# A change to a kernel

A Trainium2 kernel in Tile. Each change is traced through the code before it is run; then its result is given, and at the end why.

## The inputs

From the reference program:

~~~python
D_MODEL = 1024
BATCH = 1
SEQ = 512
DEPTH = 1
CHUNK = 64
Q_BLOCK = 128
N_MEM = 256
HEAD_DIM = 64
A_HEADS = 4
A_QK_DIM = HEAD_DIM
A_V_DIM = 2 * HEAD_DIM
B_HEADS = 8
B_DIM = HEAD_DIM
B_LEFT_CHUNKS = 8
B_BAND = B_LEFT_CHUNKS + 1
REL_CLIP = 128
C_HEADS = 4
C_DIM = 128
D_FF = 2816
ROPE_THETA = 10000.0
EPS = 1e-6
NEG = -1e30
N_BRANCH = 3
A_Q = A_HEADS * 2 * A_QK_DIM
A_V = A_HEADS * A_V_DIM
B_W = B_HEADS * B_DIM
C_W = C_HEADS * C_DIM
BRANCH_W = 512
IN_COLS = 2 * A_Q + A_V + 3 * B_W + C_W
kernel_name = "hybrid_streaming_diff_chunk_mem_layer"
_first_inputs = setup_inputs
_narrow_inputs = setup_inputs
~~~

The reference program's inputs, by name, type and shape:

~~~text
x: float32 [1, 512, 1024]
mem: float32 [1, 256, 1024]
ffn1_norm: float32 [1, 1024]
ffn1_wg: float32 [1, 1024, 2816]
ffn1_wu: float32 [1, 1024, 2816]
ffn1_wd: float32 [1, 2816, 1024]
mix_norm: float32 [1, 1024]
w_in: float32 [1, 1024, 3584]
a_q_norm: float32 [1, 64]
a_k_norm: float32 [1, 64]
a_lambda: float32 [1, 4, 64]
a_sub_norm: float32 [1, 128]
b_q_norm: float32 [1, 64]
b_k_norm: float32 [1, 64]
b_rel_bias: float32 [1, 8, 257]
mem_norm: float32 [1, 1024]
w_mem_kv: float32 [1, 1024, 1024]
c_q_norm: float32 [1, 128]
c_k_norm: float32 [1, 128]
w_gate: float32 [1, 1024, 3072]
b_gate: float32 [1, 3072]
w_branch: float32 [1, 3, 512, 1024]
w_out: float32 [1, 1024, 1024]
ffn2_norm: float32 [1, 1024]
ffn2_wg: float32 [1, 1024, 2816]
ffn2_wu: float32 [1, 1024, 2816]
ffn2_wd: float32 [1, 2816, 1024]
final_norm: float32 [1, 1024]
~~~

## The kernel

This version passes the check below. Parts that the changes do not touch are left out, as marked.

~~~python
import math
from contextlib import ExitStack
import numpy as np
import concourse.bass as bass
import concourse.tile as tile
from concourse import mybir
from concourse.masks import make_identity
from concourse._compat import with_exitstack
F32 = mybir.dt.float32
F32R = mybir.dt.float32r
AF = mybir.ActivationFunctionType
ALU = mybir.AluOpType
AX = mybir.AxisListType
PSUM = bass.MemoryType.PSUM
P = 128
D = 1024
S = 512
NT = S // P
ND = D // P
DFF = 2816
NF = DFF // P
NM = 256
NMT = NM // P
EPS = 1e-6
NEG = -1e30
AHEAD = 600
PLAN_C0 = "p2 c.qt p2 c.sc p2 f4 c.sc2 p3 f2 c.qt f2 c.pt f4 c.pv"
PLAN_C = "c.sc f1 p2 u.ot c.ot p2 u.pt c.sc2 p2 u.qt p3 c.qt f1 u.sc f1 c.pt f1 u.pv f1 c.pv"
PLAN_A = "c.sc p2 c.ot c.sc2 p3 u.pt p2 u.qt u.ot p2 c.pt f2 u.sc f1 u.pv c.pv f3"
PLAN_B = "p5 u.pt p2 u.qt u.ot p2 f1 u.sc f1 u.pv f4"
PLAN_END = "p2 u.ot p1 u.pt p1 u.qt f1 u.sc f1 u.pv"
WARM = 32
LAMBDA_INIT = 0.8 - 0.6 * math.exp(-0.3 * 0)
C_SCALE = 128 ** -0.5
@with_exitstack
def layer_kernel(ctx: ExitStack, tc: tile.TileContext, a: dict, out: bass.AP):
    nc = tc.nc
    base = ctx.enter_context(tc.tile_pool(name="base", bufs=1))
    pp = ctx.enter_context(tc.tile_pool(name="pp", bufs=1, space=PSUM, reuse_waits="tile"))
    BANKS = {"s": 2, "g": 2, "p": 1, "o": 1, "t": 2}
    def f32(ap):
        return ap.bitcast(F32)
    def bank(tag):
        return pp.tile([P, 512], F32, tag=tag, name="ps_" + tag, bufs=BANKS[tag])
    turn = [0]
    def pair():
        tags = (("s", "s"), ("g", "g"), ("p", "o"))[turn[0] % 3]
        turn[0] += 1
        return [bank(t) for t in tags]
    def buf4k(name):
        return base.tile([P, 1024], F32, tag="raw", name=name, bufs=5)
    def split(raw, hi, lo, engine=None):
        nc.scalar.copy(out=hi, in_=raw)
        (engine or nc.vector).tensor_tensor(out=lo, in0=raw, in1=f32(hi), op=ALU.subtract)
    norm_pool = [None]
    def scratch(name):
        if isinstance(norm_pool[0], list):
            parts = norm_pool[0]
            parts.append(parts.pop(0))
            return parts[-1]
        pool, tag, bufs = norm_pool[0]
        return pool.tile([P, 1024], F32, tag=tag, name=name, bufs=bufs)
    def load(src, n):
        raw = buf4k("wraw")[:, :n]
        dst = raw
        if len(src.shape) == 3:
            dst = raw.rearrange("p (a b) -> p a b", a=src.shape[1])
        nc.sync.dma_start(out=dst, in_=src)
        return raw
    def weight(src, n, pool=None, tags=("whi", "wlo"), bufs=4, raw=None, engine=None):
        if raw is None:
            raw = load(src, n)
        hi, lo = ((pool or base).tile([P, 1024], F32R, tag=t, name=t, bufs=bufs)[:, :n] for t in tags)
        split(raw, hi, lo, engine)
        return hi, lo
    def mm3(ps, st, mv, first, last):
        nc.tensor.matmul(ps, lhsT=st[0], rhs=mv[0], start=first, stop=False)
        nc.tensor.matmul(ps, lhsT=st[0], rhs=mv[1], start=False, stop=False)
        return nc.tensor.matmul(ps, lhsT=st[1], rhs=mv[0], start=False, stop=last)
    def tiny(name, n=8, bufs=4):
        return base.tile([P, 8], F32, tag="y_" + name, name=name, bufs=bufs)[:, :n]
    def rsqrt(ms, who=""):
        n = ms.shape[-1]
        rs = tiny("rs" + who, n)
        nc.gpsimd.tensor_tensor(out=rs, in0=ms, in1=mhalf[:, :n], op=ALU.pow)
        return rs
    def rsqrt_mean(ss, n, inv, who):
        ms = tiny("ms" + who, n)
        nc.vector.tensor_scalar(out=ms, in0=ss, scalar1=inv, scalar2=EPS, op0=ALU.mult, op1=ALU.add)
        return rsqrt(ms, who)
    def load_gain(name):
        g = scratch("gain")
        nc.sync.dma_start(out=g, in_=a[name].partition_broadcast(P))
        return g[:, :512], g[:, 512:]
    def square_half(src, dump, ss):
        nc.scalar.activation(out=dump, in_=src, func=AF.Square, scale=1.0 / 32.0, accum_out=ss)
    def norm_half(xn, src, rs, gain, dh):
        d = slice(dh * 512, dh * 512 + 512)
        nc.vector.scalar_tensor_tensor(out=xn[:, d], in0=src[:, d], scalar=rs, in1=gain[dh],
                                       op0=ALU.mult, op1=ALU.mult)
    def transpose_half(xn, hh, hl, t, dh):
        ps = bank("t")
        for k in range(4):
            c = (dh * 4 + k) * P
            nc.tensor.transpose(ps[:, k * P:(k + 1) * P], xn[:, c:c + P], ident)
        cols = slice(t * P, (t + 1) * P)
        split(ps.rearrange("p (k t) -> p k t", k=4), hh[:, dh * 4:dh * 4 + 4, cols], hl[:, dh * 4:dh * 4 + 4, cols])
    def norm_T(src, ss, gain, h, t):
        ms = tiny("ms", 1)
        nc.vector.tensor_scalar(out=ms, in0=ss[:, 0:1], scalar1=EPS, scalar2=ss[:, 1:2], op0=ALU.add, op1=ALU.add)
        rs = rsqrt(ms)
        xn = scratch("xn")
        for dh in range(2):
            norm_half(xn, src, rs, gain, dh)
            transpose_half(xn, h[0], h[1], t, dh)
    def rows_T(src, gain, h, t):
        ss = tiny("ss", 2)
        dump = scratch("sq")
        for dh in range(2):
            d = slice(dh * 512, dh * 512 + 512)
            square_half(src[:, d], dump[:, d], ss[:, dh:dh + 1])
        norm_T(src, ss, gain, h, t)
    def new_hT():
        hh = base.tile([P, ND, S], F32R, tag="hh", name="hh")
        hl = base.tile([P, ND, S], F32R, tag="hl", name="hl")
        return hh, hl
    memp = tc.tile_pool(name="memp", bufs=1, reuse_waits="tile")
    mem_pool = memp.__enter__()
    norm_pool[0] = (mem_pool, "norm", 3)
    x_dram = nc.dram_tensor("x_mid", (S, D), F32, kind="Internal").ap()
    x_sb = base.tile([P, NT, D], F32, tag="xy", name="x_sb")
    x_v = a["x"].rearrange("(t p) d -> p t d", p=P)
    w1_raw = []
    for t in range(NT):
        nc.sync.dma_start(out=x_sb[:, t, :], in_=x_v[:, t, :])
        if t == 0:
# ... lines 137 to 139 left out
    ident = base.tile([P, P], F32, name="ident")
    make_identity(nc, ident)
    identr = base.tile([P, P], F32R, name="identr")
    nc.vector.tensor_copy(out=identr, in_=ident)
    mhalf = base.tile([P, 8], F32, name="mhalf")
    nc.vector.memset(mhalf, -0.5)
    warm = bank("s")
    for _ in range(WARM):
        nc.tensor.transpose(warm[:, 0:P], ident, ident)
    def add_product(x_sb, stat, nk, w, scale, after=None, rest_tags=None, after_half=None):
        chunks = [(k, min(2, nk - k)) for k in range(0, nk, 2)]
        ntail = 3
        sss = {}
        for dh in range(2):
            d = slice(dh * 512, dh * 512 + 512)
            acc = pair() + pair()
            def chunk(c, *where):
                k0, n = c
                src = w[k0 * P:(k0 + n) * P, d].rearrange("(k p) d -> p k d", p=P)
                return weight(src, n * 512, *where)
            def mms(t, c, wc):
                k0, n = c
                for k in range(n):
                    mm3(acc[t], stat(k0 + k, t), (wc[0][:, k * 512:k * 512 + 512], wc[1][:, k * 512:k * 512 + 512]),
                        k0 + k == 0, k0 + k == nk - 1)
            for c in chunks[:-ntail]:
                wc = chunk(c)
                for t in range(NT):
                    mms(t, c, wc)
            where = [(base, rest_tags, 2)] * 2 + [()] if rest_tags else [()] * ntail
            rest = [(c, chunk(c, *wh)) for c, wh in zip(chunks[-ntail:], where)]
            for t in range(NT):
                for c, wc in rest:
                    mms(t, c, wc)
                nc.vector.scalar_tensor_tensor(out=x_sb[:, t, d], in0=acc[t], scalar=scale, in1=x_sb[:, t, d],
                                               op0=ALU.mult, op1=ALU.add)
                if after:
                    if dh == 0:
                        sss[t] = tiny("sst", 2)
                    square_half(x_sb[:, t, d], acc[t], sss[t][:, dh:dh + 1])
                    if dh == 1:
                        after(t, sss[t])
                    elif after_half:
                        after_half(t)
    def ffn(pre, x_sb, h, after, between=None, raws=None, after_half=None):
        w1 = a[pre + "_w1"]
        wd = a[pre + "_wd"]
        hh, hl = h
        nf = NF // 2
        with tc.tile_pool(name=pre, bufs=1, reuse_waits="tile") as fp:
            for half in range(2):
                f0 = half * nf
                gt = []
                def up_mm(ps, w, c0, c1):
                    for k in range(ND):
                        o = slice(k * P, (k + 1) * P)
                        mm3(ps[:, c0:c1], (w[0][:, o], w[1][:, o]), (hh[:, k, c0:c1], hl[:, k, c0:c1]),
                            k == 0, k == ND - 1)
                def finish(ps_g, ps_u):
                    sg = fp.tile([P, S], F32, tag="sg", name="sg", bufs=2)
                    nc.scalar.activation(out=sg, in_=ps_g, func=AF.Silu)
                    pr = fp.tile([P, S], F32, tag="pr", name="pr", bufs=2)
                    nc.vector.tensor_tensor(out=pr, in0=sg, in1=ps_u, op=ALU.mult)
                    gh = fp.tile([P, S], F32R, tag="gh", name="gh", bufs=nf)
                    gl = fp.tile([P, S], F32R, tag="gl", name="gl", bufs=nf)
                    split(pr, gh, gl)
                    gt.append((gh, gl))
                ft = 0
                while ft < nf:
                    group = 2 if half == 0 and ft == 0 else 1
                    ws, pss = [], []
                    for i in range(group):
                        if raws and half == 0 and ft + i == 0:
                            ws.append([weight(None, 1024, raw=r, engine=nc.gpsimd) for r in raws])
                        else:
                            ws.append([weight(w1[f0 + ft + i, j], 1024) for j in range(2)])
                        pss.append(pair())
                    for c0, c1 in [(0, 256), (256, 512)] if group == 2 else [(0, 512)]:
                        for i in range(group):
                            for j in range(2):
                                up_mm(pss[i][j], ws[i][j], c0, c1)
                    for i in range(group):
                        finish(*pss[i])
                    ft += group
                def stat(k, t):
                    return tuple(g[:, t * P:(t + 1) * P] for g in gt[k])
                add_product(x_sb, stat, nf, wd[f0 * P:(f0 + nf) * P, :], 0.5, after if half else None,
                            after_half=after_half if half else None)
                if half == 0 and between:
                    between()
    mT = [mem_pool.tile([P, ND, NM], F32R, name=n) for n in ("mh", "ml")]
    def mem_rows():
        gain = load_gain("mem_norm")
        for t in range(NMT):
            mt = scratch("mt")
            nc.sync.dma_start(out=mt, in_=a["mem"][t * P:(t + 1) * P, :])
            rows_T(mt, gain, mT, t)
    h1 = new_hT()
    for t in range(NT):
        rows_T(x_sb[:, t, :], gain1, h1, t)
    mix_in = {}
    def row_mix(t, ss):
        if t == 0:
            mix_in["g"] = load_gain("mix_norm")
            mix_in["h"] = new_hT()
        norm_T(x_sb[:, t, :], ss, mix_in["g"], mix_in["h"], t)
        nc.sync.dma_start(out=x_dram[t * P:(t + 1) * P, :], in_=x_sb[:, t, :])
    ffn("ffn1", x_sb, h1, row_mix, between=mem_rows, raws=w1_raw)
    h2 = mix_in["h"]
    def heads(ap, n):
        return ap.rearrange("p (h d) -> p h d", h=n)
    def rows_product(acc, actT, w, c0, **where):
        for c in range(4):
            wc = weight(w[c * 256:(c + 1) * 256, c0:c0 + 512].rearrange("(k p) n -> p k n", p=P), 1024, **where)
            for t, ps in enumerate(acc):
                for j in range(2):
                    k, o = 2 * c + j, slice(j * 512, j * 512 + 512)
                    mm3(ps, tuple(m[:, k, t * P:(t + 1) * P] for m in actT), (wc[0][:, o], wc[1][:, o]),
                        k == 0, k == ND - 1)
        return acc
    def head_norm(src, dst, sq):
        nh, hd = src.shape[1], src.shape[2]
        nc.scalar.activation(out=sq, in_=src, func=AF.Square)
        ss = tiny("hss", nh)
        nc.vector.tensor_reduce(out=ss, in_=sq, axis=AX.X, op=ALU.add)
        rs = rsqrt_mean(ss, nh, 1.0 / hd, "h")
        nc.vector.tensor_tensor(out=dst, in0=src, in1=rs.unsqueeze(2).broadcast_to([P, nh, hd]), op=ALU.mult)
    def norm4(ps, yn, sq, gain):
        head_norm(heads(ps, 4), heads(yn, 4), heads(sq, 4))
        v = heads(yn, 4)
        nc.vector.tensor_tensor(out=v, in0=v, in1=gain.unsqueeze(1).broadcast_to([P, 4, 128]), op=ALU.mult)
        return yn
    def heads_T(yn, dst, cols):
        ps = bank("t")
        for h in range(4):
            nc.tensor.transpose(ps[:, h * P:(h + 1) * P], yn[:, h * P:(h + 1) * P], ident)
        split(heads(ps, 4), dst[0][:, :, cols], dst[1][:, :, cols])
    mem_w = dict(pool=mem_pool, tags=("mwh", "mwl"), bufs=2)
    gck, gcq = (mem_pool.tile([P, P], F32, name="gc" + n) for n in "kq")
    for g, n in ((gck, "k"), (gcq, "q")):
        nc.sync.dma_start(out=g, in_=a[f"c_{n}_norm"].partition_broadcast(P))
    mkT = [base.tile([P, 4, NM], F32R, tag="w4", name=n, bufs=2) for n in ("mkh", "mkl")]
    mk_ps = rows_product([bank("s") for _ in range(NMT)], mT, a["w_mem_kv"], 0, **mem_w)
    for t in range(NMT):
        yn = mem_pool.tile([P, 512], F32, tag="mk", name="mk", bufs=3)
        sq = mem_pool.tile([P, 512], F32, tag="mk", name="mksq", bufs=3)
        heads_T(norm4(mk_ps[t], yn, sq, gck), mkT, slice(t * P, (t + 1) * P))
    cq_ps = rows_product([bank(t) for t in ("p", "g", "g", "o")], h2, a["w_in"], 3072)
    y_sb = base.tile([P, ND, S], F32, tag="xy", name="y_sb")
    c_rows = y_sb[:, ND - NT:, :]
    for t in range(NT):
        sq = mem_pool.tile([P, 512], F32, tag="mk", name="cqsq", bufs=3)
        norm4(cq_ps[t], c_rows[:, t, :], sq, gcq)
    lam = mem_pool.tile([P, 512], F32, tag="mk", name="lam", bufs=3)
# ... lines 294 to 297 left out
    le = base.tile([P, 4], F32, name="le")
# ... lines 299 to 301 left out
    nc.vector.tensor_scalar(out=nlam, in0=le[:, 1:2], scalar1=-LAMBDA_INIT, scalar2=le[:, 0:1],
                            op0=ALU.add, op1=ALU.subtract)
    mv_ps = rows_product([bank("s") for _ in range(NMT)], mT, a["w_mem_kv"], 512, **mem_w)
    mv = base.tile([P, NMT, 512], F32, tag="kx", name="mv", bufs=2)
    for t in range(NMT):
        nc.scalar.copy(out=mv[:, t, :], in_=mv_ps[t])
    memp.__exit__(None, None, None)
    norm_pool[0] = (base, "raw", 5)
    mix = tc.tile_pool(name="mix", bufs=1, reuse_waits="tile")
    mp = mix.__enter__()
    def bcast(name, src, n):
        g = mp.tile([P, n], F32, name=name)
        nc.sync.dma_start(out=g, in_=src.partition_broadcast(P))
        return g
    gsub = bcast("gsub", a["a_sub_norm"], 128)
    nc.vector.tensor_scalar(out=gsub, in0=gsub, scalar1=1.0 - LAMBDA_INIT, scalar2=None, op0=ALU.mult)
    gb = mp.tile([P, 2, 64], F32, name="gb")
    ga = mp.tile([P, 2, 64], F32, name="ga")
    for g, pre in ((ga, "a"), (gb, "b")):
# ... lines 321 to 323 left out
    cg = mp.tile([P, NT, 2, 64], F32, name="cg")
    sg = mp.tile([P, NT, 2, 64], F32, name="sg")
# ... lines 326 to 335 left out
    hb = mp.tile([P, 24], F32, name="hb")
# ... lines 337 to 339 left out
    def p_tile(name):
        return mp.tile([P, 512], F32, tag="p", name=name, bufs=4)
    def pT_tile(name):
        return mp.tile([P, 512], F32, tag="pT", name=name, bufs=2)
    def proj_rows(ps, chunks, t, n):
        cols = slice(t * P, (t + 1) * P)
        for k in range(ND):
            w = chunks[k // 2]
            o = slice((k % 2) * n, (k % 2) * n + n)
            mm3(ps[:, :n], (h2[0][:, k, cols], h2[1][:, k, cols]), (w[0][:, o], w[1][:, o]), k == 0, k == ND - 1)
            yield
    def new_oT(name):
        return (mp.tile([P, 4, S], F32R, tag="oh", name=name + "h", bufs=2),
                mp.tile([P, 4, S], F32R, tag="ol", name=name + "l", bufs=2))
    def p_transposed(pt, n):
        ps = bank("t")
        for j in range(n):
            nc.tensor.transpose(ps[:, j * P:(j + 1) * P], pt[:, j * P:(j + 1) * P], ident)
        pT = pT_tile("pT")
        nc.scalar.copy(out=pT[:, :n * P], in_=ps[:, :n * P])
        return pT
    class MemStep:
        def __init__(self, i):
            self.i = i
            self.qs = slice(i * P, (i + 1) * P)
        def qt(self):
            self.cq = [mp.tile([P, 4, P], F32R, tag="gt", name=n, bufs=2) for n in ("cqh", "cql")]
            heads_T(c_rows[:, self.i, :], self.cq, slice(0, P))
        def sc(self):
            self.sum = tiny("csum", 4)
            self.pts = []
            self.scores(0)
        def sc2(self):
            self.scores(1)
# ... lines 374 to 388 left out
        def pt(self):
            self.pT = [p_transposed(pt, 4) for pt in self.pts]
        def pv(self):
            self.o = bank("s")
            for hp, pT in enumerate(self.pT):
                for j in range(4):
                    h, m = 2 * hp + j // NMT, j % NMT
                    hs = slice(h * P, (h + 1) * P)
                    nc.tensor.matmul(self.o[:, hs], lhsT=pT[:, j * P:(j + 1) * P], rhs=mv[:, m, hs],
                                     start=m == 0, stop=m == NMT - 1)
            nc.vector.reciprocal(out=self.sum, in_=self.sum)
            self.ot_sb = c_rows[:, self.i, :]
            nc.vector.tensor_tensor(out=heads(self.ot_sb, 4), in0=heads(self.o, 4),
                                    in1=self.sum.unsqueeze(2).broadcast_to([P, 4, P]), op=ALU.mult)
        def ot(self):
            ps = bank("t")
            for h in range(4):
                nc.tensor.transpose(ps[:, h * P:(h + 1) * P], self.ot_sb[:, h * P:(h + 1) * P], ident)
            split(heads(ps, 4), oc[0][:, :, self.qs], oc[1][:, :, self.qs])
    class Unit:
        def __init__(self, u):
            self.u, self.isa = u, u < 4
            self.ws = None
        def start(self):
            self.ws = [weight(a["w_u"][self.u, c], 768) for c in range(4)]
            self.qk = mp.tile([P, 4, S], F32R, tag="qk", name="qk", bufs=2)
            self.kx = base.tile([P, 2, S], F32R, tag="kx", name="kx", bufs=2)
            self.v = mp.tile([P, NT, P], F32, tag="vt", name="vt", bufs=2)
            if not self.isa:
                self.wb = base.tile([P, 2, 512], F32, tag="w4", name="wb", bufs=2)
                for c in range(2):
                    nc.sync.dma_start(out=self.wb[:, c, :], in_=a["relb"][(self.u - 4) * 2 + c])
                nc.gpsimd.memset(self.wb[0:64, :, 448:512], NEG)
    class UnitStep:
        def __init__(self, unit, i):
            self.un, self.i = unit, i
            self.qs = slice(i * P, (i + 1) * P)
        def proj(self):
# ... lines 427 to 431 left out
            with tc.high_priority(offset=AHEAD):
                x = heads(ps[:, 0:256], 4)
                sq = mp.tile([P, 4, 64], F32, tag="squ", name="squ", bufs=2)
# ... lines 435 to 439 left out
                y2 = mp.tile([P, 4, 64], F32, tag="y2", name="y2", bufs=2)
                xq, y2q = (v.rearrange("p (g c) d -> p g c d", g=2) for v in (x, y2))
                def rep(tab):
                    return tab.unsqueeze(2).broadcast_to([P, 2, 2, tab.shape[-1]])
                if un.isa:
                    yb = mp.tile([P, 4, 64], F32, tag="yb", name="yb", bufs=2)
# ... lines 446 to 455 left out
                hl = mp.tile([P, 4, 3, 64], F32R, tag="hl3", name="hl3", bufs=2)
# ... lines 457 to 505 left out
        def pt(self):
            self.pT = [p_transposed(pt, self.i + 1) for pt in self.pts]
        def pv(self):
# ... lines 509 to 515 left out
            self.ot_sb = ot = mp.tile([P, P], F32, tag="ot", name="ot", bufs=3)
# ... lines 517 to 526 left out
        def ot(self):
            un = self.un
            ps = self.o[:, P:2 * P]
            nc.tensor.transpose(ps, self.ot_sb, ident)
            split(ps, *(v[:, un.u % 4, self.qs] for v in oTs[un.u // 4]))
    def weight_blocks(src):
        for c in range(src.shape[0]):
            raw = load(src[c], 768)
            hi = mp.tile([P, 768], F32R, tag="fh", name="fh", bufs=2)
            lo = mp.tile([P, 768], F32R, tag="fl", name="fl", bufs=2)
            split(raw, hi, lo)
            for j in range(6):
                yield hi[:, j * P:(j + 1) * P], lo[:, j * P:(j + 1) * P]
    def gate(n, d, ws, dst):
        ps = bank("g")
        for k in range(ND):
            mm3(ps, next(ws), (h2[0][:, k, :], h2[1][:, k, :]), k == 0, k == ND - 1)
            if k == ND - 1:
                nc.scalar.activation(out=dst, in_=ps, func=AF.Tanh, scale=0.5, bias=hb[:, n * ND + d:n * ND + d + 1])
            yield
    def branch(d, ws, oT, g, first, done):
        ps = bank("g")
        for k in range(4):
            mm3(ps, next(ws), tuple(v[:, k, :] for v in oT), k == 0, k == 3)
            if k == 3:
                y = y_sb[:, d, :]
                nc.vector.scalar_tensor_tensor(out=g, in0=g, scalar=1.0, in1=ps, op0=ALU.add, op1=ALU.mult)
                if not first:
                    nc.gpsimd.tensor_tensor(out=y, in0=y, in1=g, op=ALU.add)
                if done:
                    done(d)
            yield
    def gates_first(n):
        ws = weight_blocks(a["w_gf"])
        for d in range(ND):
            yield from gate(n, d, ws, y_sb[:, d, :])
        for d in range(ND):
            yield from branch(d, ws, oc, y_sb[:, d, :], True, None)
    def gate_pieces(n, done=None):
        ws = weight_blocks(a["w_gb"][n])
        for d0 in range(0, ND, 2):
            gts = [mp.tile([P, S], F32, tag="gt", name="gt", bufs=2) for _ in range(2)]
            for j, gt in enumerate(gts):
                yield from gate(n, d0 + j, ws, gt)
            for j, gt in enumerate(gts):
                yield from branch(d0 + j, ws, oTs[n], gt, False, done)
    def advance(gen, n):
        for _ in range(n):
            next(gen, None)
# ... lines 576 to 580 left out
    def due(kind, stage):
        most = 1 if stage == "qt" and kind == "c" else NT
        steps = todo[kind, stage][:most]
        del todo[kind, stage][:most]
        for st in steps:
            with tc.high_priority(offset=AHEAD):
                getattr(st, stage)()
            if stage in nxt[kind]:
                todo[kind, nxt[kind][stage]].append(st)
    def born(kind, step):
        todo[kind, "qt"].append(step)
    def run(step, plan):
        work = {"p": step.proj() if step else fill, "f": fill}
        for item in plan.split():
            if "." in item:
                due(*item.split("."))
            else:
                advance(work[item[0]], int(item[1:]))
        if step:
            born("u", step)
    yT = []
    def y_done(d):
        if d == 0:
            yT.append(new_oT("y"))
        if d == 4:
            yT.append([mp.tile([P, 4, S], F32R, tag="qk", name=n, bufs=2) for n in ("yh", "yl")])
        yh, yl = (v[:, d % 4, :] for v in yT[d // 4])
        nc.scalar.mul(out=yh, in_=y_sb[:, d, :], mul=0.5)
        nc.vector.scalar_tensor_tensor(out=yl, in0=y_sb[:, d, :], scalar=0.5, in1=f32(yh),
                                       op0=ALU.mult, op1=ALU.subtract)
    def fillers():
        yield from gates_first(2)
        yield from gate_pieces(0)
        yield from gate_pieces(1, y_done)
    with tc.manual_schedule(engines={mybir.EngineType.PE}):
# ... lines 616 to 618 left out
        for u in range(8):
            un = Unit(u)
            for i in range(NT):
                if u in (0, 4) and i == 2:
                    oTs.append(new_oT("o" + "ab"[u // 4]))
                run(UnitStep(un, i), (PLAN_C0 if i == 0 else PLAN_C) if u == 0 else PLAN_A if u < 4 else PLAN_B)
        for _ in range(3):
            run(None, PLAN_END)
        for _ in fill:
            pass
    x_sb = base.tile([P, NT, D], F32, tag="xy", name="x_sb")
    for t in range(NT):
        nc.sync.dma_start(out=x_sb[:, t, :], in_=x_dram[t * P:(t + 1) * P, :])
    ffn_in = {}
    def row_ffn(t, ss):
        if t == 0:
            parts = [mp.tile([P, NT, 512], F32, tag=tag, name="norms", bufs=2) for tag in ("oh", "ol")]
            parts = [v.rearrange("p a b -> p (a b)")[:, o:o + 1024] for v in parts for o in (0, 1024)]
            norm_pool[0] = parts[:1]
            ffn_in["g"] = load_gain("ffn2_norm")
            norm_pool[0] = parts[1:]
            ffn_in["h"] = new_hT()
        norm_T(x_sb[:, t, :], ss, ffn_in["g"], ffn_in["h"], t)
    add_product(x_sb, lambda k, t: tuple(v[:, k % 4, t * P:(t + 1) * P] for v in yT[k // 4]), ND, a["w_out"], 1.0,
                row_ffn, rest_tags=("kx", "w4"))
    norm_pool[0] = (base, "raw", 5)
    mix.__exit__(None, None, None)
    gf = []
    def row_half(t):
        if t == 0:
            gf.extend(load_gain("final_norm"))
        v = x_sb[:, t, :512]
        nc.gpsimd.tensor_tensor(out=v, in0=v, in1=gf[0], op=ALU.mult)
    def row_out(t, ss):
        ms = tiny("ms", 1)
        nc.vector.tensor_scalar(out=ms, in0=ss[:, 0:1], scalar1=EPS, scalar2=ss[:, 1:2], op0=ALU.add, op1=ALU.add)
        rs = rsqrt(ms)
        xn = scratch("xn")
        nc.scalar.mul(out=xn[:, :512], in_=x_sb[:, t, :512], mul=rs)
        nc.sync.dma_start(out=out[t * P:(t + 1) * P, :512], in_=xn[:, :512])
        norm_half(xn, x_sb[:, t, :], rs, gf, 1)
        nc.scalar.dma_start(out=out[t * P:(t + 1) * P, 512:], in_=xn[:, 512:])
    ffn("ffn2", x_sb, ffn_in["h"], row_out, after_half=row_half)
def _rope_table():
    half = 32
    inv = np.float32(10000.0) ** (-np.arange(half, dtype=np.float32) / np.float32(half))
    ang = np.arange(S, dtype=np.float32)[:, None] * inv.astype(np.float32)[None, :]
    c, s = np.cos(ang).astype(np.float32), np.sin(ang).astype(np.float32)
    return np.ascontiguousarray(np.stack([np.concatenate([c, c], 1), np.concatenate([-s, s], 1)], 1))
def _layout(inputs):
# ... lines 669 to 674 left out
        r[k] = c(f[k][0])
    for pre in ("ffn1", "ffn2"):
        w = np.stack([f[pre + "_wg"][0], f[pre + "_wu"][0]])
        w = w.reshape(2, ND, P, NF, P).transpose(3, 0, 2, 1, 4)
        r[pre + "_w1"] = c(w).reshape(NF, 2, P, ND * P)
    w = f["w_in"][0][:, :3072].reshape(4, 2, P, 2, 3, 4, P)
    w = w.transpose(3, 5, 0, 2, 1, 4, 6)
    r["w_u"] = c(w).reshape(8, 4, P, 768)
    w = f["w_gate"][0].reshape(ND, P, 3, ND, P).transpose(2, 3, 1, 0, 4)
    b = f["w_branch"][0].reshape(3, 4, P, ND, P).transpose(0, 3, 2, 1, 4)
# ... lines 685 to 692 left out
def kernel(**inputs):
# ... lines 694 to 697 left out
    for name, v in _layout(inputs).items():
        arrays[f"in_{name}"] = v
        aps[name] = nc.dram_tensor(f"in_{name}", v.shape, mybir.dt.from_np(v.dtype), kind="ExternalInput").ap()
    out = nc.dram_tensor("out", (S, D), F32, kind="ExternalOutput").ap()
# ... lines 702 to 706 left out
~~~

## The check

Each version is built for the chip and then run in the instruction-level simulator with its race detector on. The run must end, and the outputs must be finite and agree with the reference within bounds. A version can fail by a data race, a semaphore race, a deadlock, NaN or inf, wrong values, a read of memory that it has not written, or a refusal by the build. The simulator fills memory that was never written with NaN and refuses most reads of bytes that still belong to an earlier tile. Tile gives a tile its slot at its first write; tiles of one tag take their slots in the order in which the code first writes them, while other ready work may be reordered; a deadlock over slots is found when the kernel is built.

## Change 1, to the kernel above

~~~diff
--- before.py
+++ after.py
@@ -30,6 +30,8 @@
 PLAN_B = "p5 u.pt p2 u.qt u.ot p2 f1 u.sc f1 u.pv f4"
 PLAN_END = "p2 u.ot p1 u.pt p1 u.qt f1 u.sc f1 u.pv"
 WARM = 32
+CHUNKS = (4, 6, 6, 6)
+HS = S // 2
 LAMBDA_INIT = 0.8 - 0.6 * math.exp(-0.3 * 0)
 C_SCALE = 128 ** -0.5
 @with_exitstack
@@ -113,20 +115,69 @@
         for dh in range(2):
             norm_half(xn, src, rs, gain, dh)
             transpose_half(xn, h[0], h[1], t, dh)
-    def rows_T(src, gain, h, t):
+    def right_pool(name):
+        return tc.tile_pool(name=name, bufs=1, side="right", reuse_waits="tile")
+    def new_M(pool):
+        mh, ml = (pool.tile([P, 7, 4, HS], F32R, name=n) for n in ("mhi", "mlo"))
+        return {i: (mh[:, i - 1], ml[:, i - 1]) for i in range(1, 8)}
+    quarters = [0]
+    def quarter():
+        quarters[0] += 1
+        return base.tile([P, 1024], F32, tag=("w4", "kx")[quarters[0] % 2], name="quarter", bufs=2)
+    def k4(ap):
+        return ap.rearrange("p (k t) -> p k t", k=4)
+    class Operands:
+        def __init__(self, M, raw):
+            self.M, self.raw = M, raw
+        def rows(self, src, ss, gain, t):
+            ms = tiny("ms", 1)
+            nc.vector.tensor_scalar(out=ms, in0=ss[:, 0:1], scalar1=EPS, scalar2=ss[:, 1:2], op0=ALU.add, op1=ALU.add)
+            rs = rsqrt(ms)
+            xn = scratch("xn")
+            for dh in range(2):
+                norm_half(xn, src, rs, gain, dh)
+                ps = bank("t")
+                for k in range(4):
+                    c = (dh * 4 + k) * P
+                    nc.tensor.transpose(ps[:, k * P:(k + 1) * P], xn[:, c:c + P], ident)
+                nc.scalar.copy(out=self.raw[dh][:, :, t * P:(t + 1) * P], in_=k4(ps))
+            self.combine(t)
+        def combine(self, t):
+            M, (r0, r1) = self.M, self.raw
+            sub = nc.vector.tensor_tensor
+            cols, first = slice(t * P, (t + 1) * P), slice(t % 2 * P, (t % 2 + 1) * P)
+            def part(i, raw, c):
+                split(raw, M[i][0][:, :, c], M[i][1][:, :, c])
+            if t < 2:
+                part(1, r0[:, :, cols], cols)
+                part(2, r1[:, :, cols], cols)
+                return
+            if t == 2:
+                self.t1, self.t2 = k4(quarter()), k4(quarter())
+            t1, t2 = self.t1, self.t2
+            sub(out=t1[:, :, first], in0=r0[:, :, cols], in1=r0[:, :, first], op=ALU.subtract)
+            sub(out=t2[:, :, first], in0=r1[:, :, cols], in1=t1[:, :, first], op=ALU.subtract)
+            part(6, t2[:, :, first], first)
+            if t == 3:
+                lo, hi = slice(0, HS), slice(HS, S)
+                split(t1, *M[5])
+                t3, t4 = k4(quarter()), k4(quarter())
+                sub(out=t3, in0=r1[:, :, hi], in1=r0[:, :, hi], op=ALU.subtract)
+                split(t3, *M[7])
+                sub(out=t4, in0=r1[:, :, lo], in1=t2, op=ALU.subtract)
+                split(t4, *M[4])
+                split(r1[:, :, hi], *M[3])
+    def squares(src):
         ss = tiny("ss", 2)
         dump = scratch("sq")
         for dh in range(2):
             d = slice(dh * 512, dh * 512 + 512)
             square_half(src[:, d], dump[:, d], ss[:, dh:dh + 1])
-        norm_T(src, ss, gain, h, t)
-    def new_hT():
-        hh = base.tile([P, ND, S], F32R, tag="hh", name="hh")
-        hl = base.tile([P, ND, S], F32R, tag="hl", name="hl")
-        return hh, hl
+        return ss
+    Mp = right_pool("M1")
+    M1 = new_M(Mp.__enter__())
     memp = tc.tile_pool(name="memp", bufs=1, reuse_waits="tile")
-    mem_pool = memp.__enter__()
-    norm_pool[0] = (mem_pool, "norm", 3)
+    norm_pool[0] = (memp.__enter__(), "norm", 3)
     x_dram = nc.dram_tensor("x_mid", (S, D), F32, kind="Internal").ap()
     x_sb = base.tile([P, NT, D], F32, tag="xy", name="x_sb")
     x_v = a["x"].rearrange("(t p) d -> p t d", p=P)
@@ -146,10 +197,21 @@
     warm = bank("s")
     for _ in range(WARM):
         nc.tensor.transpose(warm[:, 0:P], ident, ident)
-    def add_product(x_sb, stat, nk, w, scale, after=None, rest_tags=None, after_half=None):
-        chunks = [(k, min(2, nk - k)) for k in range(0, nk, 2)]
+    def add_rows(x_sb, acc, t, dh, scale, after=None, after_half=None, sss={}):
+        d = slice(dh * 512, dh * 512 + 512)
+        nc.vector.scalar_tensor_tensor(out=x_sb[:, t, d], in0=acc, scalar=scale, in1=x_sb[:, t, d],
+                                       op0=ALU.mult, op1=ALU.add)
+        if after:
+            if dh == 0:
+                sss[t] = tiny("sst", 2)
+            square_half(x_sb[:, t, d], acc, sss[t][:, dh:dh + 1])
+            if dh == 1:
+                after(t, sss[t])
+            elif after_half:
+                after_half(t)
+    def add_product(x_sb, stat, nk, w, scale, after, rest_tags):
+        chunks = [(k, 2) for k in range(0, nk, 2)]
         ntail = 3
-        sss = {}
         for dh in range(2):
             d = slice(dh * 512, dh * 512 + 512)
             acc = pair() + pair()
@@ -166,86 +228,217 @@
                 wc = chunk(c)
                 for t in range(NT):
                     mms(t, c, wc)
-            where = [(base, rest_tags, 2)] * 2 + [()] if rest_tags else [()] * ntail
+            where = [(base, rest_tags, 2)] * 2 + [()]
             rest = [(c, chunk(c, *wh)) for c, wh in zip(chunks[-ntail:], where)]
             for t in range(NT):
                 for c, wc in rest:
                     mms(t, c, wc)
-                nc.vector.scalar_tensor_tensor(out=x_sb[:, t, d], in0=acc[t], scalar=scale, in1=x_sb[:, t, d],
-                                               op0=ALU.mult, op1=ALU.add)
-                if after:
-                    if dh == 0:
-                        sss[t] = tiny("sst", 2)
-                    square_half(x_sb[:, t, d], acc[t], sss[t][:, dh:dh + 1])
-                    if dh == 1:
-                        after(t, sss[t])
-                    elif after_half:
-                        after_half(t)
-    def ffn(pre, x_sb, h, after, between=None, raws=None, after_half=None):
+                add_rows(x_sb, acc[t], t, dh, scale, after)
+    class Job:
+        def __init__(self, prep, run, blocks=1):
+            self.prep, self.run, self.blocks = prep, run, blocks
+    def run_jobs(jobs, ring):
+        made = alive = 0
+        for n, job in enumerate(jobs):
+            while made < len(jobs) and (made <= n or alive + jobs[made].blocks <= ring):
+                alive += jobs[made].blocks
+                jobs[made].got = jobs[made].prep() if jobs[made].prep else None
+                made += 1
+            with tc.manual_schedule(engines={mybir.EngineType.PE}):
+                job.run(job.got)
+            alive -= job.blocks
+    def ffn(pre, x_sb, M, fp, after, raws=None, before_last=None, after_half=None):
         w1 = a[pre + "_w1"]
         wd = a[pre + "_wd"]
-        hh, hl = h
-        nf = NF // 2
-        with tc.tile_pool(name=pre, bufs=1, reuse_waits="tile") as fp:
-            for half in range(2):
-                f0 = half * nf
-                gt = []
-                def up_mm(ps, w, c0, c1):
-                    for k in range(ND):
-                        o = slice(k * P, (k + 1) * P)
-                        mm3(ps[:, c0:c1], (w[0][:, o], w[1][:, o]), (hh[:, k, c0:c1], hl[:, k, c0:c1]),
-                            k == 0, k == ND - 1)
-                def finish(ps_g, ps_u):
-                    sg = fp.tile([P, S], F32, tag="sg", name="sg", bufs=2)
-                    nc.scalar.activation(out=sg, in_=ps_g, func=AF.Silu)
-                    pr = fp.tile([P, S], F32, tag="pr", name="pr", bufs=2)
-                    nc.vector.tensor_tensor(out=pr, in0=sg, in1=ps_u, op=ALU.mult)
-                    gh = fp.tile([P, S], F32R, tag="gh", name="gh", bufs=nf)
-                    gl = fp.tile([P, S], F32R, tag="gl", name="gl", bufs=nf)
-                    split(pr, gh, gl)
-                    gt.append((gh, gl))
-                ft = 0
-                while ft < nf:
-                    group = 2 if half == 0 and ft == 0 else 1
-                    ws, pss = [], []
-                    for i in range(group):
-                        if raws and half == 0 and ft + i == 0:
-                            ws.append([weight(None, 1024, raw=r, engine=nc.gpsimd) for r in raws])
-                        else:
-                            ws.append([weight(w1[f0 + ft + i, j], 1024) for j in range(2)])
-                        pss.append(pair())
-                    for c0, c1 in [(0, 256), (256, 512)] if group == 2 else [(0, 512)]:
-                        for i in range(group):
-                            for j in range(2):
-                                up_mm(pss[i][j], ws[i][j], c0, c1)
-                    for i in range(group):
-                        finish(*pss[i])
-                    ft += group
-                def stat(k, t):
-                    return tuple(g[:, t * P:(t + 1) * P] for g in gt[k])
-                add_product(x_sb, stat, nf, wd[f0 * P:(f0 + nf) * P, :], 0.5, after if half else None,
-                            after_half=after_half if half else None)
-                if half == 0 and between:
-                    between()
-    mT = [mem_pool.tile([P, ND, NM], F32R, name=n) for n in ("mh", "ml")]
+        RING = 6
+        spot = [0]
+        def block(raw):
+            spot[0] += 1
+            if spot[0] % RING < 4:
+                return weight(None, 1024, raw=raw)
+            return weight(None, 1024, fp, ("fhi", "flo"), RING - 4, raw=raw)
+        def mm7(ps, blk, m, first):
+            for j in range(2):
+                c = slice(j * HS, (j + 1) * HS)
+                for k in range(4):
+                    o = slice((j * 4 + k) * P, (j * 4 + k + 1) * P)
+                    st, mv = tuple(w[:, o] for w in blk), tuple(v[:, k, :] for v in M[m])
+                    for n, (x, y) in enumerate(((st[0], mv[0]), (st[0], mv[1]), (st[1], mv[0]))):
+                        nc.tensor.matmul(ps[:, c], lhsT=x, rhs=y, start=first and j + k + n == 0,
+                                         stop=k == 3 and n == 2, skip_group_check=True)
+        class Item:
+            def __init__(self, ft, G, g0, raws):
+                self.ft, self.G, self.g0 = ft, G, g0
+                self.raws = list(raws or [])
+                self.pr = [None, None]
+            def raw(self, i):
+                while len(self.raws) <= i:
+                    n = len(self.raws)
+                    self.raws.append(load(w1[self.ft + n // 2, n % 2], 1024))
+                return self.raws[i]
+            def prep(self, p):
+                add = nc.vector.tensor_tensor
+                if p == 1:
+                    return block(self.raw(0))
+                if p == 2:
+                    return block(self.raw(1))
+                if p == 6:
+                    self.s1, self.s2 = quarter(), quarter()
+                    add(out=self.s1, in0=self.raw(2), in1=self.raw(3), op=ALU.add)
+                    add(out=self.s2, in0=self.s1, in1=self.raw(0), op=ALU.subtract)
+                    return block(self.s2)
+                if p == 5:
+                    got = block(self.s1)
+                    self.s4 = quarter()
+                    add(out=self.s4, in0=self.raw(1), in1=self.s2, op=ALU.subtract)
+                    return got
+                if p == 7:
+                    s3 = quarter()
+                    add(out=s3, in0=self.raw(0), in1=self.raw(2), op=ALU.subtract)
+                    return block(s3)
+                if p == 4:
+                    return block(self.raw(3))
+                return block(self.s4)
+            def snap(self):
+                v = fp.tile([P, 512], F32, tag="snap", name="snap", bufs=3)
+                nc.scalar.copy(out=v, in_=self.y)
+                return v
+            def plus(self, ps, v):
+                c = fp.tile([P, 512], F32, tag="cc", name="cc", bufs=3)
+                nc.vector.tensor_tensor(out=c, in0=ps, in1=v, op=ALU.add)
+                return c
+            def gated(self, c, f, th):
+                if self.pr[f] is None:
+                    self.pr[f] = fp.tile([P, S], F32, tag="pr", name="pr", bufs=3)
+                    self.n = 0
+                sg = fp.tile([P, HS], F32, tag="sg", name="sg", bufs=2)
+                nc.scalar.activation(out=sg, in_=c[:, :HS], func=AF.Silu)
+                pr, cols = self.pr[f], slice(th * HS, (th + 1) * HS)
+                nc.vector.tensor_tensor(out=pr[:, cols], in0=sg, in1=c[:, HS:], op=ALU.mult)
+            def done(self, f):
+                split(self.pr[f], *(v[:, self.g0 + f, :] for v in self.G))
+            def run(self, p, blk):
+                if p == 1:
+                    self.y = bank("s")
+                    mm7(self.y, blk, 1, True)
+                    self.p1 = self.snap()
+                elif p == 2:
+                    x = bank("g")
+                    mm7(x, blk, 2, True)
+                    self.gated(self.plus(x, self.p1), 0, 0)
+                elif p == 6:
+                    mm7(self.y, blk, 6, False)
+                    self.u2 = self.snap()
+                elif p == 5:
+                    self.z = bank("p" if self.ft // 2 % 2 else "o")
+                    mm7(self.z, blk, 5, True)
+                elif p == 7:
+                    mm7(self.y, blk, 7, False)
+                    self.u3 = self.snap()
+                    self.gated(self.plus(self.z, self.u3), 1, 1)
+                elif p == 4:
+                    mm7(self.y, blk, 4, False)
+                    self.gated(self.y, 1, 0)
+                    self.done(1)
+                else:
+                    mm7(self.z, blk, 3, False)
+                    self.gated(self.plus(self.z, self.u2), 0, 1)
+                    self.done(0)
+        def product(item, p):
+            return Job(lambda: item.prep(p), lambda blk: item.run(p, blk))
+        ft = 0
+        for n, nf in enumerate(CHUNKS):
+            last = n == len(CHUNKS) - 1
+            G = [fp.tile([P, 6, S], F32R, tag=t, name=t) for t in ("gh", "gl")]
+            items = [Item(ft + i, G, i, raws if ft + i == 0 else None) for i in range(0, nf, 2)]
+            w = wd[ft * P:(ft + nf) * P, :]
+            order = []
+            if ft == 0:
+                order += [(items[0], 1), (items[0], 2), (items[1], 1), (items[1], 2)]
+            else:
+                order += [(items[0], 1), (items[0], 2)]
+            for i, item in enumerate(items):
+                order += [(item, 6), (item, 5), (item, 7)]
+                if i + 1 < len(items) and not (ft == 0 and i == 0):
+                    order += [(items[i + 1], 1)]
+                if ft == 0 and i == 0:
+                    order += [(item, 4), (item, 3)]
+                elif i + 1 < len(items):
+                    order += [(item, 4), (item, 3), (items[i + 1], 2)]
+            jobs = [product(*o) for o in order]
+            end = [product(items[-1], 4), product(items[-1], 3)]
+            z, other = ("p", "o") if (ft + nf) // 2 % 2 == 0 else ("o", "p")
+            for dh in range(2):
+                d = slice(dh * 512, dh * 512 + 512)
+                acc = []
+                def chunk(k, d=d):
+                    return weight_block(w[k * P:(k + 2) * P, d].rearrange("(k p) d -> p k d", p=P))
+                def weight_block(src):
+                    return block(load(src, 1024))
+                def mms(t, k0, wc, acc, G=G, nf=nf):
+                    for k in range(k0, k0 + 2):
+                        o = slice((k - k0) * 512, (k - k0) * 512 + 512)
+                        mm3(acc[t], tuple(g[:, k, t * P:(t + 1) * P] for g in G), (wc[0][:, o], wc[1][:, o]),
+                            k == 0, k == nf - 1)
+                def banks(acc, dh=dh, z=z, other=other):
+                    acc.extend(bank(t) for t in (("g", "g", "s", other) if dh == 0 else ("s", z, "g", "g")))
+                if dh == 0 or not last:
+                    def run(wc, k, acc=acc, mms=mms, banks=banks, nf=nf, dh=dh, last=last):
+                        if k == 0:
+                            banks(acc)
+                        for t in range(NT):
+                            mms(t, k, wc, acc)
+                            if k == nf - 2:
+                                add_rows(x_sb, acc[t], t, dh, 0.5, after if last else None, after_half)
+                    for k in range(0, nf, 2):
+                        jobs.append(Job(lambda k=k, chunk=chunk: chunk(k), lambda wc, k=k, run=run: run(wc, k)))
+                        if dh == 0 and k == 0:
+                            jobs += end
+                else:
+                    run_jobs(jobs, RING)
+                    jobs = []
+                    if before_last:
+                        before_last()
+                    banks(acc)
+                    ws = [chunk(k) for k in range(0, nf, 2)]
+                    for t in range(NT):
+                        for i, wc in enumerate(ws):
+                            mms(t, 2 * i, wc, acc)
+                        add_rows(x_sb, acc[t], t, dh, 0.5, after)
+            run_jobs(jobs, RING)
+            ft += nf
+    def new_G_as_raw(fp):
+        return [fp.tile([P, 6, S], F32R, tag=t, name=t).bitcast(F32)[:, 0:4, :] for t in ("gh", "gl")]
+    fpool = tc.tile_pool(name="ffn1", bufs=1, reuse_waits="tile")
+    fp = fpool.__enter__()
+    ops = Operands(M1, new_G_as_raw(fp))
+    for t in range(NT):
+        ops.rows(x_sb[:, t, :], squares(x_sb[:, t, :]), gain1, t)
+    mix_in = {}
     def mem_rows():
+        Mp.__exit__(None, None, None)
+        mix_in["h2p"] = right_pool("h2p")
+        p = mix_in["h2p"].__enter__()
+        mix_in["h"] = tuple(p.tile([P, ND, S], F32R, name=n) for n in ("hh", "hl"))
+        mix_in["mTp"] = right_pool("mTp")
+        p = mix_in["mTp"].__enter__()
+        mix_in["mT"] = [p.tile([P, ND, NM], F32R, name=n) for n in ("mh", "ml")]
         gain = load_gain("mem_norm")
         for t in range(NMT):
             mt = scratch("mt")
             nc.sync.dma_start(out=mt, in_=a["mem"][t * P:(t + 1) * P, :])
-            rows_T(mt, gain, mT, t)
-    h1 = new_hT()
-    for t in range(NT):
-        rows_T(x_sb[:, t, :], gain1, h1, t)
-    mix_in = {}
+            norm_T(mt, squares(mt), gain, mix_in["mT"], t)
     def row_mix(t, ss):
         if t == 0:
             mix_in["g"] = load_gain("mix_norm")
-            mix_in["h"] = new_hT()
         norm_T(x_sb[:, t, :], ss, mix_in["g"], mix_in["h"], t)
         nc.sync.dma_start(out=x_dram[t * P:(t + 1) * P, :], in_=x_sb[:, t, :])
-    ffn("ffn1", x_sb, h1, row_mix, between=mem_rows, raws=w1_raw)
-    h2 = mix_in["h"]
+    ffn("ffn1", x_sb, M1, fp, row_mix, raws=w1_raw, before_last=mem_rows)
+    h2, mT = mix_in["h"], mix_in["mT"]
+    fpool.__exit__(None, None, None)
+    memp.__exit__(None, None, None)
+    memp = tc.tile_pool(name="memw", bufs=1, reuse_waits="tile")
+    mem_pool = memp.__enter__()
     def heads(ap, n):
         return ap.rearrange("p (h d) -> p h d", h=n)
     def rows_product(acc, actT, w, c0, **where):
@@ -306,7 +499,10 @@
     for t in range(NMT):
         nc.scalar.copy(out=mv[:, t, :], in_=mv_ps[t])
     memp.__exit__(None, None, None)
+    mix_in["mTp"].__exit__(None, None, None)
     norm_pool[0] = (base, "raw", 5)
+    mix_o = tc.tile_pool(name="mixo", bufs=1, reuse_waits="tile")
+    mo = mix_o.__enter__()
     mix = tc.tile_pool(name="mix", bufs=1, reuse_waits="tile")
     mp = mix.__enter__()
     def bcast(name, src, n):
@@ -349,8 +545,8 @@
             mm3(ps[:, :n], (h2[0][:, k, cols], h2[1][:, k, cols]), (w[0][:, o], w[1][:, o]), k == 0, k == ND - 1)
             yield
     def new_oT(name):
-        return (mp.tile([P, 4, S], F32R, tag="oh", name=name + "h", bufs=2),
-                mp.tile([P, 4, S], F32R, tag="ol", name=name + "l", bufs=2))
+        return (mo.tile([P, 4, S], F32R, tag="oh", name=name + "h", bufs=2),
+                mo.tile([P, 4, S], F32R, tag="ol", name=name + "l", bufs=2))
     def p_transposed(pt, n):
         ps = bank("t")
         for j in range(n):
@@ -411,7 +607,7 @@
             self.ws = None
         def start(self):
             self.ws = [weight(a["w_u"][self.u, c], 768) for c in range(4)]
-            self.qk = mp.tile([P, 4, S], F32R, tag="qk", name="qk", bufs=2)
+            self.qk = mo.tile([P, 4, S], F32R, tag="qk", name="qk", bufs=2)
             self.kx = base.tile([P, 2, S], F32R, tag="kx", name="kx", bufs=2)
             self.v = mp.tile([P, NT, P], F32, tag="vt", name="vt", bufs=2)
             if not self.isa:
@@ -603,7 +799,7 @@
         if d == 0:
             yT.append(new_oT("y"))
         if d == 4:
-            yT.append([mp.tile([P, 4, S], F32R, tag="qk", name=n, bufs=2) for n in ("yh", "yl")])
+            yT.append([mo.tile([P, 4, S], F32R, tag="qk", name=n, bufs=2) for n in ("yh", "yl")])
         yh, yl = (v[:, d % 4, :] for v in yT[d // 4])
         nc.scalar.mul(out=yh, in_=y_sb[:, d, :], mul=0.5)
         nc.vector.scalar_tensor_tensor(out=yl, in0=y_sb[:, d, :], scalar=0.5, in1=f32(yh),
@@ -626,23 +822,32 @@
             run(None, PLAN_END)
         for _ in fill:
             pass
+    mix.__exit__(None, None, None)
+    mix_in["h2p"].__exit__(None, None, None)
+    Mp = right_pool("M2")
+    rawp = right_pool("raw2")
+    M2 = new_M(Mp.__enter__())
+    rp = rawp.__enter__()
+    ops = Operands(M2, [rp.tile([P, 4, S], F32, name=n) for n in ("raw0", "raw1")])
     x_sb = base.tile([P, NT, D], F32, tag="xy", name="x_sb")
     for t in range(NT):
         nc.sync.dma_start(out=x_sb[:, t, :], in_=x_dram[t * P:(t + 1) * P, :])
     ffn_in = {}
     def row_ffn(t, ss):
         if t == 0:
-            parts = [mp.tile([P, NT, 512], F32, tag=tag, name="norms", bufs=2) for tag in ("oh", "ol")]
+            parts = [mo.tile([P, NT, 512], F32, tag=tag, name="norms", bufs=2) for tag in ("oh", "ol")]
             parts = [v.rearrange("p a b -> p (a b)")[:, o:o + 1024] for v in parts for o in (0, 1024)]
             norm_pool[0] = parts[:1]
             ffn_in["g"] = load_gain("ffn2_norm")
             norm_pool[0] = parts[1:]
-            ffn_in["h"] = new_hT()
-        norm_T(x_sb[:, t, :], ss, ffn_in["g"], ffn_in["h"], t)
+        ops.rows(x_sb[:, t, :], ss, ffn_in["g"], t)
     add_product(x_sb, lambda k, t: tuple(v[:, k % 4, t * P:(t + 1) * P] for v in yT[k // 4]), ND, a["w_out"], 1.0,
-                row_ffn, rest_tags=("kx", "w4"))
+                row_ffn, ("kx", "w4"))
     norm_pool[0] = (base, "raw", 5)
-    mix.__exit__(None, None, None)
+    rawp.__exit__(None, None, None)
+    mix_o.__exit__(None, None, None)
+    fpool = tc.tile_pool(name="ffn2", bufs=1, reuse_waits="tile")
+    fp = fpool.__enter__()
     gf = []
     def row_half(t):
         if t == 0:
@@ -658,7 +863,9 @@
         nc.sync.dma_start(out=out[t * P:(t + 1) * P, :512], in_=xn[:, :512])
         norm_half(xn, x_sb[:, t, :], rs, gf, 1)
         nc.scalar.dma_start(out=out[t * P:(t + 1) * P, 512:], in_=xn[:, 512:])
-    ffn("ffn2", x_sb, ffn_in["h"], row_out, after_half=row_half)
+    ffn("ffn2", x_sb, M2, fp, row_out, after_half=row_half)
+    fpool.__exit__(None, None, None)
+    Mp.__exit__(None, None, None)
 def _rope_table():
     half = 32
     inv = np.float32(10000.0) ** (-np.arange(half, dtype=np.float32) / np.float32(half))
@@ -675,7 +882,7 @@
         r[k] = c(f[k][0])
     for pre in ("ffn1", "ffn2"):
         w = np.stack([f[pre + "_wg"][0], f[pre + "_wu"][0]])
-        w = w.reshape(2, ND, P, NF, P).transpose(3, 0, 2, 1, 4)
+        w = w.reshape(2, 2, 4, P, NF, P).transpose(4, 1, 3, 0, 2, 5)
         r[pre + "_w1"] = c(w).reshape(NF, 2, P, ND * P)
     w = f["w_in"][0][:, :3072].reshape(4, 2, P, 2, 3, 4, P)
     w = w.transpose(3, 5, 0, 2, 1, 4, 6)
~~~

### Trace

1. Diff inventory.
 - Constants: `CHUNKS = (4, 6, 6, 6)`, `HS = 256`.
 - `rows_T`/`new_hT` give way to `right_pool`, `new_M` (7 moving operands), `quarter` (tags "w4"/"kx", 2 buffers each), `Operands`, `squares`.
 - `add_rows` is split from `add_product`; `rest_tags` becomes mandatory.
 - `Job`/`run_jobs`, with PE in manual order.
 - `ffn` is rewritten: 6-block ring over "whi"/"wlo" and "fhi"/"flo", `mm7`, `Item` with up to four raw loads, banks s/g/p/o.
 - `mem_rows` moves to `before_last`; h2 and mT move to right-side pools.
 - oh/ol/qk move to pool `mixo`; M2 and raw2 pools are added; `_layout` splits K in halves.

2. Layout and algebra. `reshape(2, 2, 4, P, NF, P).transpose(4, 1, 3, 0, 2, 5)` gives (f, K half, p, gate/up, k, column). So raw 0..3 of an item are A11, A12, A21, A22. `Operands` gives t1 = B12−B11, t2 = B22−t1, t3 = B22−B12, t4 = B21−t2. Weight sums: s1 = A21+A22, s2 = s1−A11, s3 = A11−A21, s4 = A12−s2. Results: C11 = P1+P2; y after 6 is U2; after 7 it is U3; C22 = z(P5)+U3; C21 = y+P4, where t4 has flipped sign; C12 = P5+P3+U2. These are Winograd's products. `mm7` indexes `(j * 4 + k) * P`, which fits (gate/up, k).

3. PSUM flags. `start=first and j + k + n == 0` fires once per bank. The Trainium skill's PSUM page says this clears the bits of the whole 2 KiB bank, so columns 256..511 are overwritten at j = 1, k = 0, n = 0 and then accumulate. Products 6, 7 and 4 then add into y, and copies between them are ordered by dependencies. Values hold.

4. Banks. Chunk 0: y0 and y1 take both "s" banks; z0 (ft 0) is "o", z1 (ft 2) is "p". At dh = 0, k = 0, y0 is finished, so acc takes g, g, s and `other`: (0+4)//2 % 2 = 0, so z = "p", other = "o". z1 stays in "p" until product 3. dh = 1 takes s, p, g, g afterwards. Chunk 1: z goes o, p, o; 10//2 % 2 = 1 gives z = "o". Consistent.

5. Block ring. Spots 1,2,3,6 use base and 4,5 use fp. Spot 7 reuses spot 1's slot, spot 10 reuses spot 4's. At most 6 are alive under `alive + jobs[made].blocks <= ring`. No block waits on a later job.

6. Space. Base: raw 20480, whi/wlo 32768, xy 16384, w4 8192, kx 8192, identities 1024, small tiles about 2 KB, so about 89 KB. ffn1 phase adds M1 57344, memp 12288, and fp 24576+16384+6144+6144+6144+2048 = 61440: about 215 KiB. Is that over the roughly 208 KiB in the skill's SBUF page? The previous ffn1 phase held base plus hh/hl (about 119 KiB), memp 51 KiB and fp 52 KiB, about 222 KiB, and it built. The new total is smaller than one already accepted.

7. Right-side lifetimes. `run_jobs(jobs, RING)` precedes `before_last()`, so every reader of M1 has been traced before `Mp.__exit__`. h2p then mTp open; mTp closes first, and h2p closes before M2 and raw2 open. raw2 closes before M2. Nesting is sound, and the initial raw halves in "gh"/"gl" end with `combine(3)`.

8. Raw slots in a middle chunk. `buf4k` has `tag="raw"` and `bufs=5`, unchanged. Order: (0,1) (0,2) (0,6) (0,5) (0,7) (1,1) (0,4) (0,3) (1,2) (1,6). Item 0 loads four tiles; after 7 only raw 3 is still needed. Item 1's raw 0 takes the fifth slot; later loads find freed slots. Four or five tiles are enough here.

9. Raw slots in the first chunk. Here `order += [(items[0], 1), (items[0], 2), (items[1], 1), (items[1], 2)]` precedes (0,6). `run_jobs` calls `prep` strictly in list order. In ffn2, where `raws` is None, the loads are:
 - L1 = item 0 raw 0, L2 = item 0 raw 1
 - L3 = item 1 raw 0, L4 = item 1 raw 1
 - (0,6): `in0=self.raw(2), in1=self.raw(3)` gives L5 and L6.

 Can any of L1..L5 be released before L6 is written?
 - L1 is read by `add(out=self.s2, in0=self.s1, in1=self.raw(0)` and again in prep 7. s2 needs s1, which needs L6.
 - L2 is read by `add(out=self.s4, in0=self.raw(1), in1=self.s2`, which again needs s1.
 - L3 is read in item 1's preps 6 and 7. These need item 1's raw 2 and 3, written to the same tag after L6.
 - L4 is read in item 1's prep 5, after item 1's s2.
 - L5 is an operand of the very add that needs L6.

 Five slots are held and the sixth DMA needs one. Each holder waits, directly or through tag order, for that DMA. Reordering other ready work frees nothing, since the tile is released only after all its readers.

10. Does ffn1 meet the same thing? `w1_raw` is filled in left-out lines. If its two tiles come from `load`, then with L3..L6 the same six are wanted at its first chunk. Even if not, the ffn2 count in step 9 rests on printed lines only: every raw there comes from `load(w1[...])` and hence `buf4k`.

11. Quarters. Item 0 takes s1, s2, s4, s3 over four slots of "w4"/"kx". Item 1's come after item 0's block 3 has read s4. These would drain if the raw slots did.

12. Weighing. Algebra, flags, banks, ring and pools close. The raw tag does not: the special order for `ft == 0` needs six live tiles where `bufs=5`. No schedule escapes it, and the cycle over slots should be found when the kernel is built, before any value exists. The forecast is a deadlock.

Verdict before the run: it deadlocks (chance of passing: 4 in 100).

### Result

The version deadlocked.

~~~text
DeadlockException: Deadlock detected!
Tile wraw_275 (needed by I-276, InstDMACopy from kernel.py::70) is waiting for a slot of tag 'raw' of pool 'base' (bufs=5); all of that tag's slots are held by wraw_259, wraw_265, wraw_273, wraw_74, wraw_77.
Tile ps_t_3922 (needed by I-3923, InstMatmult from kernel.py::107) is waiting for a slot of tag 't' of pool 'pp' (bufs=2); all of that tag's slots are held by ps_t_3895, ps_t_3903.
If the tiles on a line above must be live at the same time, raise bufs= for their tag or give some of them another tag.
  line 909, in kernel: with tile.TileContext(nc, schedule_with_timeline_sim=True) as tc:
~~~

## Trying a fix

Steps 9 and 10 found it, in ffn1 already: `wraw_74` and `wraw_77` are likely item 0's preloaded `w1_raw`; `wraw_259` and `wraw_265` are likely item 1's raw 0 and 1, `wraw_273` item 0's raw 2. `wraw_275`, its raw 3, is the sixth tile under `bufs=5`.

~~~diff
--- before.py
+++ after.py
@@ -282,4 +282,6 @@
                     return block(self.raw(0))
                 if p == 2:
+                    if self.ft == 2:
+                        return block(load(w1[self.ft, 1], 1024))
                     return block(self.raw(1))
                 if p == 6:
~~~

Only item 1 of the first chunk has `ft == 2`. Its early product 2 now reads a tile freed after the split, so item 0's raw 3 finds a fifth slot; `raw(2)` reloads raw 1 later, when at most four tiles live. Both ffn calls are covered. No space is added, unlike `bufs=6`, which would grow the crowded mix phase. The risk left is a hidden later fault, in bank order, a right-side pool or the values. Chance of passing: 77 in 100.

The patched version passed the check.

The run confirms that five raw slots suffice once item 1's early raw 1 is not kept; it was not run on a chip. The patch cures the fault and keeps the early order. It costs one more load: item 1's raw 1 is fetched twice in each `ffn`. Which tiles `wraw_74` and `wraw_77` are rests on left-out lines. Step 10 had not settled "in ffn1 already"; it left that open.

## Why change 1 failed

The rule is that a tile keeps its slot until its last reader, so the build deadlocks when all slots of a tag are held by tiles whose last readers wait, directly or through tag order, for another tile of that tag that has no slot yet. It comes from the message and the slot behaviour given under the check. The old `ffn` split each weight's raw directly, so no raw waited for a later one. The `ps_t` line is likely downstream.

On a chip. The build stops while the instructions are being ordered, so no program exists and nothing reaches a chip.

The trace in hindsight. The forecast was right, and step 9 decided it. Step 9 made its count in ffn2, and step 10 left ffn1 open because the lines filling `w1_raw` are left out. The low ids among the holders likely place the stop in ffn1's first chunk. The ffn2 case was never reached in the failing run, but its printed lines give the same count.

Step 6's space doubt is settled for the build: the patched version adds no space, builds and passes. That pass also bears out steps 2 to 5 and 7 in the simulator. Step 8's count, that five slots are enough in a middle chunk, is borne out too, since the patched version keeps `bufs=5`. Step 11's condition, "if the raw slots did", is met, and the quarters drain.

To carry over. When a change loads tiles of a tag earlier or keeps them for a later reader, count at each load the new tile and the tiles of that tag whose last reader cannot run before that load. Compare the peak with `bufs`, separately for any special first-chunk order. A tile whose readers can all run without the new tile does not count, since the load can wait for its slot.
